# A change to a kernel

A Trainium2 kernel in Tile. Each change is traced through the code before it is run; then its result is given, and at the end why.

## The reference

~~~python
import math
import jax, jax.numpy as jnp
from jax import lax
import numpy as np
D_MODEL = 2048
BATCH = 1
SEQ = 512
DEPTH = 2
D_FOURIER = D_MODEL // 2
FOURIER_GROUPS = 8
FOURIER_GROUP_DIM = D_FOURIER // FOURIER_GROUPS
V_HEAD_DIM = 128
D_ATTN = D_MODEL // 2
N_HEADS = D_ATTN // V_HEAD_DIM
QK_NOPE_DIM = 128
QK_ROPE_DIM = 64
QK_HEAD_DIM = QK_NOPE_DIM + QK_ROPE_DIM
Q_LORA_RANK = D_MODEL // 4
KV_LORA_RANK = D_MODEL // 8
D_MIX = D_FOURIER + D_ATTN
IN_SPLITS = (D_FOURIER, D_FOURIER, Q_LORA_RANK, KV_LORA_RANK, QK_ROPE_DIM, D_ATTN)
D_IN = sum(IN_SPLITS)
ROPE_THETA = 10000.0
Q_BLOCK = 128
NORM_EPS = 1e-6
DEEPNORM_ALPHA = (2 * DEPTH) ** 0.25
DEEPNORM_BETA = (8 * DEPTH) ** -0.25
kernel_name = "hybrid_fnet_mla_deepnorm_adaln"
def _layernorm(x, g=None, b=None):
    xf = x.astype(jnp.float32)
    mu = jnp.mean(xf, axis=-1, keepdims=True)
    var = jnp.mean(jnp.square(xf - mu), axis=-1, keepdims=True)
    y = (xf - mu) * lax.rsqrt(var + NORM_EPS)
    if g is not None:
        y = y * g.astype(jnp.float32) + b.astype(jnp.float32)
    return y.astype(x.dtype)
def _rmsnorm(x, g):
    xf = x.astype(jnp.float32)
    y = xf * lax.rsqrt(jnp.mean(jnp.square(xf), axis=-1, keepdims=True) + NORM_EPS)
    return (y * g.astype(jnp.float32)).astype(x.dtype)
def _rope_tables(positions, dtype):
    inv_freq = ROPE_THETA ** (-jnp.arange(0, QK_ROPE_DIM, 2, dtype=jnp.float32) / QK_ROPE_DIM)
    ang = positions.astype(jnp.float32)[..., None] * inv_freq
    return jnp.cos(ang).astype(dtype), jnp.sin(ang).astype(dtype)
def _apply_rope(x, cos, sin):
    x1, x2 = jnp.split(x, 2, axis=-1)
    return jnp.concatenate([x1 * cos - x2 * sin, x2 * cos + x1 * sin], axis=-1)
def _fourier_mix(u, w_fmix):
    B, S, _ = u.shape
    ug = u.reshape(B, S, FOURIER_GROUPS, FOURIER_GROUP_DIM).astype(jnp.float32)
    f = jnp.real(jnp.fft.fftn(ug, axes=(1, 3), norm="ortho")).astype(u.dtype)
    y = jnp.einsum("bsgc,gcd->bsgd", f, w_fmix)
    return y.reshape(B, S, D_FOURIER)
def _mla_attention(q_nope, q_rope, k_nope, k_rope, v):
    B, S, H, _ = q_nope.shape
    nb = S // Q_BLOCK
    scale = 1.0 / math.sqrt(QK_HEAD_DIM)
    qn = q_nope.reshape(B, nb, Q_BLOCK, H, QK_NOPE_DIM).transpose(1, 0, 2, 3, 4)
    qr = q_rope.reshape(B, nb, Q_BLOCK, H, QK_ROPE_DIM).transpose(1, 0, 2, 3, 4)
    def block(args):
        qn_b, qr_b = args
        s = (jnp.einsum("bqhd,bkhd->bhqk", qn_b, k_nope)
             + jnp.einsum("bqhr,bkr->bhqk", qr_b, k_rope)).astype(jnp.float32) * scale
        p = jax.nn.softmax(s, axis=-1).astype(v.dtype)
        return jnp.einsum("bhqk,bkhd->bqhd", p, v)
    o = lax.map(block, (qn, qr))
    return o.transpose(1, 0, 2, 3, 4).reshape(B, S, H * V_HEAD_DIM)
def setup_inputs(seed: int = 0) -> dict:
    key = jax.random.key(seed)
    ks = jax.random.split(key, 16)
    f32 = jnp.float32
    x = jax.random.normal(ks[0], (BATCH, SEQ, D_MODEL), f32)
    c = jax.random.normal(ks[1], (BATCH, D_MODEL), f32)
    offs = jax.random.randint(ks[2], (BATCH, 1), 0, SEQ, dtype=jnp.int32)
    positions = (jnp.arange(SEQ, dtype=jnp.int32)[None, :] + offs).astype(jnp.int32)
    w_ada = jax.random.normal(ks[3], (DEPTH, D_MODEL, 3 * D_MODEL), f32) * D_MODEL ** -0.5
    b_ada = 0.02 * jax.random.normal(ks[4], (DEPTH, 3 * D_MODEL), f32)
    w_in = jax.random.normal(ks[5], (DEPTH, D_MODEL, D_IN), f32) * D_MODEL ** -0.5
    q_norm = 1.0 + 0.02 * jax.random.normal(ks[6], (DEPTH, Q_LORA_RANK), f32)
    w_q_b = jax.random.normal(ks[7], (DEPTH, Q_LORA_RANK, N_HEADS * QK_HEAD_DIM), f32) * Q_LORA_RANK ** -0.5
    kv_norm = 1.0 + 0.02 * jax.random.normal(ks[8], (DEPTH, KV_LORA_RANK), f32)
    w_kv_b = jax.random.normal(ks[9], (DEPTH, KV_LORA_RANK, N_HEADS * (QK_NOPE_DIM + V_HEAD_DIM)), f32) * KV_LORA_RANK ** -0.5
    w_fmix = jax.random.normal(ks[10], (DEPTH, FOURIER_GROUPS, FOURIER_GROUP_DIM, FOURIER_GROUP_DIM), f32) * FOURIER_GROUP_DIM ** -0.5
    w_out = jax.random.normal(ks[11], (DEPTH, D_MIX, D_MODEL), f32) * (D_MIX ** -0.5 * DEEPNORM_BETA)
    ln_g = 1.0 + 0.02 * jax.random.normal(ks[12], (DEPTH, D_MODEL), f32)
    ln_b = 0.02 * jax.random.normal(ks[13], (DEPTH, D_MODEL), f32)
    return {"x": x, "c": c, "positions": positions, "w_ada": w_ada, "b_ada": b_ada,
            "w_in": w_in, "q_norm": q_norm, "w_q_b": w_q_b, "kv_norm": kv_norm,
            "w_kv_b": w_kv_b, "w_fmix": w_fmix, "w_out": w_out, "ln_g": ln_g, "ln_b": ln_b}
def reference(x, c, positions, w_ada, b_ada, w_in, q_norm, w_q_b, kv_norm, w_kv_b,
              w_fmix, w_out, ln_g, ln_b):
    B, S, D = x.shape
    cos, sin = _rope_tables(positions, x.dtype)
    cos_q, sin_q = cos[:, :, None, :], sin[:, :, None, :]
    c_act = jax.nn.silu(c)
    split_pts = list(np.cumsum(IN_SPLITS)[:-1])
    for l in range(DEPTH):
        mod = c_act @ w_ada[l] + b_ada[l]
        shift, scale, gate = jnp.split(mod, 3, axis=-1)
        h = _layernorm(x) * (1.0 + scale[:, None, :]) + shift[:, None, :]
        p = h @ w_in[l]
        u_f, z_f, cq, ckv, k_r, z_a = jnp.split(p, split_pts, axis=-1)
        y_f = _fourier_mix(u_f, w_fmix[l]) * jax.nn.silu(z_f)
        q = (_rmsnorm(cq, q_norm[l]) @ w_q_b[l]).reshape(B, S, N_HEADS, QK_HEAD_DIM)
        q_nope, q_rope = q[..., :QK_NOPE_DIM], _apply_rope(q[..., QK_NOPE_DIM:], cos_q, sin_q)
        kv = (_rmsnorm(ckv, kv_norm[l]) @ w_kv_b[l]).reshape(B, S, N_HEADS, QK_NOPE_DIM + V_HEAD_DIM)
        k_nope, v = kv[..., :QK_NOPE_DIM], kv[..., QK_NOPE_DIM:]
        k_rope = _apply_rope(k_r, cos, sin)
        y_a = _mla_attention(q_nope, q_rope, k_nope, k_rope, v) * jax.nn.silu(z_a)
        y = jnp.concatenate([y_f, y_a], axis=-1) @ w_out[l]
        x = _layernorm(DEEPNORM_ALPHA * x + gate[:, None, :] * y, ln_g[l], ln_b[l])
    return x
_drawn_inputs = setup_inputs
def setup_inputs(seed=0):
    import zlib
    import numpy as np
    out = dict(_drawn_inputs(seed))
    spreads = {}
    factors = {'b_ada': 7.037, 'q_norm': 8.0, 'w_q_b': 4.681, 'kv_norm': 8.0}
    for name, (base, spread) in spreads.items():
        noise = np.random.default_rng([zlib.crc32(name.encode()), seed]).standard_normal(out[name].shape)
        drawn = base * np.exp(spread * noise) if base else spread * noise
        out[name] = __import__('jax').numpy.asarray(drawn.astype(out[name].dtype))
    for name, factor in factors.items():
        out[name] = (out[name] * factor).astype(out[name].dtype)
    return out
~~~

## The kernel

This version passes the check below. Parts that the changes do not touch are left out, as marked.

~~~python
import math
from contextlib import ExitStack
import concourse.bass as bass
import concourse.tile as tile
from concourse import mybir
from concourse.masks import make_identity
from concourse._compat import with_exitstack
F32 = mybir.dt.float32
F32R = mybir.dt.float32r
I32 = mybir.dt.int32
AF = mybir.ActivationFunctionType
ALU = mybir.AluOpType
# ... lines 13 to 15 left out
P = 128
S = 512
D = 2048
NT = S // P
NK = D // P
H = 8
G = 8
DEPTH = 2
DIN = 3904
U0, Z0, CQ0, CKV0, ZA0 = 0, 1024, 2048, 2560, 2880
# ... lines 26 to 44 left out
class Stream:
# ... lines 46 to 48 left out
    def ahead(self, raw, conv):
        self.ar, self.ac = raw, conv
    def add(self, u):
        self.units.append(u)
    def next(self):
        self.start(1)
        self.pos += 1
        return self.units[self.pos - 1].out
    def start(self, extra=0):
        i, n = self.pos, len(self.units) if self.limit is None else self.limit
        for j in range(i, min(n, i + extra + self.ac)):
            self.units[j].conv()
        for j in range(i, min(n, i + extra + self.ar)):
            self.units[j].load()
@with_exitstack
def trunk_kernel(ctx: ExitStack, tc: tile.TileContext, x, c, positions, w_ada, b_ada, w_in, q_norm,
                 w_q_b, kv_norm, w_kv_b, w_fmix, w_out, ln_g, ln_b, dft, chan, invf, odds, out):
# ... lines 66 to 77 stand in the diff
    wrp = ctx.enter_context(tc.tile_pool(name="wrp", bufs=3))
    acp = ctx.enter_context(tc.tile_pool(name="acp", bufs=2))
    bp = ctx.enter_context(tc.tile_pool(name="bp", bufs=35))
    adp = ctx.enter_context(tc.tile_pool(name="adp", bufs=6))
    t2p = ctx.enter_context(tc.tile_pool(name="t2p", bufs=9))
    smp = ctx.enter_context(tc.tile_pool(name="smp", bufs=4))
# ... lines 84 to 90 left out
    def big(shape, dt=F32R):
        return bp.tile(shape, dt, tag="b", name=nm("b"))
    def wraw(shape):
        return wrp.tile(shape, F32, tag="wr", name=nm("wr"))
    def t2(shape, dt=F32):
        return t2p.tile(shape, dt, tag="t2", name=nm("t2"))
# ... lines 97 to 100 left out
    def pm():
        return psm.tile([P, 512], F32, tag="pm", name=nm("pm"))
    def f(ap):
        return ap.bitcast(F32)
    def split(hi, lo, src):
        A.copy(hi, src)
        V.tensor_tensor(lo, src, f(hi), op=ALU.subtract)
    def mm3(o, lh, ll, rh, rl, first, last):
        PE.matmul(o, lh, rh, start=first, stop=False)
        PE.matmul(o, lh, rl, start=False, stop=False)
        PE.matmul(o, ll, rh, start=False, stop=last)
# ... lines 112 to 122 left out
    for tb in range(NT):
# ... lines 124 to 131 left out
    odd = const.tile([1, 258], F32R, name="odd")
# ... lines 133 to 139 left out
    def rsqrt_eps(dst, src, n, tag, mul=1.0):
        t = sm(n, tag + "_v")
        V.tensor_scalar(t, src, mul, EPS, op0=ALU.mult, op1=ALU.add)
        GP.tensor_tensor(dst, t, mhalf[:, :n], op=ALU.pow)
    pv = pm()
    PE.transpose(out=pv[:, :108], in_=vec, identity=ident[:108, :108])
# ... lines 146 to 152 left out
    modT = [const.tile([P, 48], F32, name=f"modT{l}") for l in range(DEPTH)]
    def ada_load(l, r, nr, pieces):
# ... lines 155 to 159 left out
        for c0, n in pieces:
            (GP if l == 1 and c0 >= 32 * P else SP).dma_start(t[:, :, o:o + n],
# ... lines 162 to 164 left out
    def ada_finish(l, red, c0, n, parts):
        m, b = (t.rearrange("p (a k) -> p a k", k=16)[:, c0 // 16:c0 // 16 + parts, c0 % 16:c0 % 16 + n]
                for t in (modT[l], vecT[:, 48 * l:48 * l + 48]))
        V.tensor_tensor(m, red.rearrange("p (a k) -> p a k", a=parts), b, op=ALU.add)
    def ada_tiles(l, pieces):
        nr = 1024 // sum(n for _, n in pieces)
        t = []
        for r0 in range(0, NK, nr):
            if r0 == 12:
# ... lines 174 to 180 stand in the diff
        two = 2 if w <= 512 else 1
        acc = acp.tile([P, 1024], F32, tag="acc", name=nm("acc"))[:, :two * w].rearrange("p (a n) -> p a n", a=two)
        for r0 in range(0, NK, nr):
            t = tiles[r0 // nr] if tiles else ada_load(l, r0, nr, pieces)
            for r in range(r0, r0 + nr):
                a = acc[:, r % two]
                if r < two:
                    V.tensor_scalar(a, t[:, r - r0], cact[:, r:r + 1], None, op0=ALU.mult)
                else:
                    V.scalar_tensor_tensor(out=a, in0=t[:, r - r0], scalar=cact[:, r:r + 1], in1=a,
                                           op0=ALU.mult, op1=ALU.add)
            if r0 + nr < NK:
                yield
        def finish():
            red = sm(8, 'red')
            for i in range(0, w // P, 4 // two):
                ps = pm()
                n = min(4 // two, w // P - i)
                for j in range(n):
                    for a in range(two):
                        o = (j * two + a) * P
                        PE.transpose(out=ps[:, o:o + P], in_=acc[:, a, (i + j) * P:(i + j + 1) * P], identity=ident)
                V.tensor_reduce(red[:, i:i + n], ps[:, :n * two * P].rearrange("p (j q) -> p j q", j=n),
                                axis=AX.X, op=ALU.add)
            ada_finish(l, red[:, :w // P], *cols)
            if cols[0] == 40:
                ps = pm()
                PE.transpose(out=ps[0:16, 0:P], in_=modT[l][:, 32:48], identity=ident)
# ... lines 209 to 214 stand in the diff
        for e in list(late):
            if steps is not None:
                e[0] -= steps
            if steps is None or e[0] <= 0:
                late.remove(e)
                e[1]()
    def pairs(k0, nk):
        return [(k, min(2, k0 + nk - k)) for k in range(k0, k0 + nk, 2)]
    STEPS = [(sum(SZ[:i]), n) for i, n in enumerate(SZ)]
    def first_blocks(k, nk):
        return ([(k * P, nk * P), (D + k * P, nk * P)],
                (k, nk, 2))
    def chunks(nk):
        return [min(4, nk - i) for i in range(0, nk, 4)]
    def background():
        for k0, nk in STEPS[1:]:
# ... lines 231 to 238 left out
    bg = background()
    stop = [False]
    credit = [0.0]
    def bg_step(n):
        finish_late(1)
        credit[0] += n
        while credit[0] >= 0.999:
            credit[0] -= 1.0
            if not stop[0]:
                stop[0] = next(bg, False)
# ... lines 249 to 274 left out
        V.tensor_tensor(nmr, nmean, rstd, op=ALU.mult)
# ... lines 276 to 278 left out
        ps = pm()
        for tb in range(NT):
# ... lines 281 to 283 left out
    def make_h(l, src, k):
        t = t2([P, S])
        A.activation(t, src, AF.Identity, scale=modT[l][:, 16 + k:17 + k], bias=modT[l][:, k:k + 1])
        hk = big([P, 2, S])
        split(hk[:, 0], hk[:, 1], t)
        return hk
    for tb in range(NT):
        normalise(xt[tb])
    def dense(src, row0, col0, n, nr=2):
        def load():
            t = wraw([P, nr, n])
            SP.dma_start(t, src[row0:row0 + nr * P, col0:col0 + n].rearrange("(r p) c -> p r c", p=P))
            return t
        def conv(t):
            h, l = big([P, nr, n]), big([P, nr, n])
            split(h, l, t)
            return h, l
# ... lines 301 to 312 stand in the diff
            V.tensor_tensor(e[:, :, 1:64], c[:, :, 1:64], c[:, :, 127:64:-1], op=ALU.add)
            V.tensor_tensor(w[:, 520:1024].rearrange("p (g c) -> p g c", c=63), c[:, :, 1:64], c[:, :, 127:64:-1],
                            op=ALU.subtract)
            A.copy(e[:, :, 0], c[:, :, 0])
            A.copy(w[:, 512:520], c[:, :, 64])
            split(hi, lo, w)
            r = orow[:, k:k + 1]
            if k == 0:
                xacc[0] = acp.tile([P, 1024], F32, tag="acc", name=nm("xacc"))
                V.tensor_scalar(xacc[0][:, :520], w[:, :520], r, None, op0=ALU.mult)
            else:
                V.scalar_tensor_tensor(out=xacc[0][:, :520], in0=w[:, :520], scalar=r, in1=xacc[0][:, :520],
                                       op0=ALU.mult, op1=ALU.add)
            return hi, lo
        return Unit(load, conv)
# ... lines 328 to 332 left out
        A.activation(hi, src, AF.Copy, scale=g)
        V.scalar_tensor_tensor(out=lo, in0=src, scalar=g, in1=f(hi), op0=ALU.mult, op1=ALU.subtract)
    def wq_unit(l, h0, nh, off, n):
        def load():
            t = wraw([P, 4, nh, n])
            for k in range(4):
                SP.dma_start(t[:, k], w_q_b[l, k * P:(k + 1) * P, :].rearrange(
                    "p (h c) -> p h c", c=192)[:, h0:h0 + nh, off:off + n])
            return t.rearrange("p k h c -> p k (h c)")
        def conv(t):
            s = [big([P, 2, 2, nh * n]) for _ in range(2)]
            for k in range(4):
                scaled(s[k // 2][:, 0, k % 2], s[k // 2][:, 1, k % 2], t[:, k], gcol(l, k))
            return lambda a, k: s[k // 2][:, a, k % 2]
        return Unit(load, conv)
    def wkv_unit(l, h0):
        def load():
            t = wraw([P, 2, 512])
            SP.dma_start(t, w_kv_b[l, :, h0 * 256:h0 * 256 + 512].rearrange("(k p) c -> p k c", p=P))
            return t
        def conv(t):
            s = [big([P, 2, 512]) for _ in range(2)]
            for k in range(2):
                scaled(s[k][:, 0], s[k][:, 1], t[:, k], kcol(l, k))
            return lambda a, k: s[k][:, a].rearrange("p (h s c) -> p h s c", h=2, s=2)
# ... lines 358 to 368 stand in the diff
                st.add(dense(src, k2 * 256, c0, n))
    for l in range(DEPTH):
# ... lines 371 to 380 stand in the diff
                st.add(fold_unit(w_in[l], k))
            add_groups(w_in[l], [ZF[1], CQ, CKV])
            for k2 in range(8):
                if k2 in (0, 4):
                    st.add(wq_unit(l, k2, 4, 128, 64))
                st.add(dense(w_in[l], k2 * 256, *ZA[1]))
        for h0 in range(0, H, 2):
            st.add(wkv_unit(l, h0))
            st.add(wq_unit(l, h0, 2, 0, 128))
        add_groups(w_out[l], [(c0, 512) for c0 in range(0, D, 512)])
        ends.append(len(st.units))
    def tm_half(banks, w, act, k0, n, first, last, tbs=range(NT)):
        wh, wl = w
        nr = wh.shape[1]
        for tb in tbs:
            ts = slice(tb * P, (tb + 1) * P)
            for i in range(nr):
                a = act[k0 + i]
                mm3(banks[tb][:, :n], a[:, 0, ts], a[:, 1, ts], wh[:, i], wl[:, i],
                    first and i == 0, last and i == nr - 1)
    def fm_half(banks, w, act, k0, first, last):
        wh, wl = w
        nr = wh.shape[1]
        for j in range(4):
            js = slice(j * P, (j + 1) * P)
            for i in range(nr):
# ... lines 407 to 436 stand in the diff
        cw, nq, dt = [[None, None], [None, None]], [], []
        cc = big([P, 2, P], F32)
        GP.dma_start(cc, chan.rearrange("a p c -> p a c"))
        wf = big([P, G, P], F32)
        SP.dma_start(wf, w_fmix[l].rearrange("g m d -> m g d"))
        for hf in range(2):
            for a in range(3):
                lhs = big([P, P], F32)
                if a < 2:
                    for d in range(2):
                        V.tensor_copy(lhs[:, d * 64:d * 64 + 64], cc[:, a, 0:64])
                else:
                    V.tensor_copy(lhs, cc[:, 0, 64:65].broadcast_to([P, P]))
                ps = pm()
# ... lines 451 to 482 left out
        V.tensor_scalar(turns, turns, MAGIC, None, op0=ALU.subtract)
# ... lines 484 to 487 left out
        A.activation(cos_t, ang, AF.Sin, scale=0.5)
        V.tensor_tensor(cos_t, cos_t, cos_t, op=ALU.mult)
        V.tensor_scalar(cos_t, cos_t, -2.0, 1.0, op0=ALU.mult, op1=ALU.add)
        return cos_t, sin_t
    xT = []
    def make_xT(k0, k1):
        for k in range(k0, k1, 2):
# ... lines 495 to 498 left out
            for i in range(2):
                A.copy(t[:, i], transposed(xt, k + i))
            xT.append(t)
# ... lines 502 to 504 left out
    st.units[0].conv()
    st.units[1].load()
    make_xT(2, XE)
    for _ in ada(0, pieces0, cols0, tiles0):
        pass
    st.units[1].conv()
    finish_late()
    h = [None] * NK
    for k in range(SZ[0]):
# ... lines 514 to 519 stand in the diff
        for i in range(2):
            for x in range(2):
                o = (i * 2 + x) * P
                PE.transpose(out=ps[:, o:o + P], in_=xh[p + 2 * x][k // 8][:, ((k + i) % 8) * P:][:, :P],
                             identity=ident)
        for i in range(2):
            m = k + i
            A.activation(t[:, i].rearrange("p x t -> p (x t)"), ps[:, i * 256:i * 256 + 256], AF.Identity,
                         scale=modT[1][:, 16 + m:17 + m], bias=modT[1][:, m:m + 1])
        V.tensor_tensor(v[:, :, 0], t[:, :, 0], t[:, :, 1], op=ALU.add)
        V.tensor_tensor(v[:, :, 1], t[:, :, 0], t[:, :, 1], op=ALU.subtract)
        if p == 0:
            A.copy(orow[:, k:k + 2], v[:, :, 1, 0])
# ... lines 533 to 539 left out
    cw = dt = xh = None
    hold = [None]
    early = []
    for l in range(DEPTH):
        sums = {}
        def tm_group(g, work=lambda: None, ada=0):
            banks = [pa() for _ in range(NT)]
# ... lines 547 to 552 left out
        def first_group():
            banks = [pa() for _ in range(4)]
            def part(w, k0, p, last):
                wh, wl = w
                for j in range(4):
                    js = slice(j * P, (j + 1) * P)
# ... lines 559 to 571 left out
            for k2 in range(NE, 8):
                fm_half(banks, st.next(), h, k2 * 2, False, k2 == 7)
            return banks
        def fm_group(work=lambda: None, ada=0):
            banks = [pa() for _ in range(4)]
            for k2 in range(8):
                fm_half(banks, st.next(), h, k2 * 2, k2 == 0, k2 == 7)
                bg_step(ada)
                if k2 < 7:
# ... lines 581 to 626 stand in the diff
                wh, wl = st.next()
                for p in range(2):
                    es, os_ = slice(p * P, p * P + P), slice(256 + p * P, 256 + p * P + P)
                    for bank, ts, cs in ((e[p], es, slice(256, 520)), (b[p], es, slice(0, 256)),
                                         (o[p], os_, slice(520, 1024))):
                        mm3(bank[:, :cs.stop - cs.start], h[k][:, 0, ts], h[k][:, 1, ts], wh[:, cs], wl[:, cs],
                            k == 0, k == NK - 1)
            un = big([P, 2, 2, 2, P])
            GP.memset(f(un), 0.0)
            ue, uo = [], []
            for p in range(2):
                t = big([P, 2, 512])
                split(t[:, 0, 256:512], t[:, 1, 256:512], e[p][:, 0:256])
                split(un[:, 0, p, 0, 120:128], un[:, 0, p, 1, 120:128], e[p][:, 256:264])
                ue.append(t)
            for p in range(2):
                t = big([P, 2, 8, 64])
                split(t[:, 0, :, 1:64], t[:, 1, :, 1:64], o[p][:, :504].rearrange("p (g c) -> p g c", c=63))
                for a in range(2):
                    V.memset(f(t[:, a, :, 0]), 0.0)
                uo.append(t.rearrange("p a g c -> p a (g c)"))
            for p in range(2):
                split(ue[p][:, 0, 0:256], ue[p][:, 1, 0:256], b[p][:, 0:256])
            onesr = t2([P, P], F32R)
            V.memset(f(onesr), 1.0)
            xa = big([P, 1024])
            xl = big([P, 1024])
            split(xa[:, :520], xl[:, :520], xacc[0][:, :520])
            xr = big([1, 2, 512])
            for c0, c1 in ((0, 256), (256, 520)):
                ps = pm()
                PE.matmul(ps[:, :c1 - c0], onesr, xa[:, c0:c1], start=True, stop=False)
                PE.matmul(ps[:, :c1 - c0], onesr, xl[:, c0:c1], start=False, stop=True)
                split(xr[0:1, 0, c0:c0 + 256], xr[0:1, 1, c0:c0 + 256], ps[0:1, 0:256])
                if c1 == 520:
                    split(un[0:1, 1, 0, 0, 120:128], un[0:1, 1, 0, 1, 120:128], ps[0:1, 256:264])
            return ue, uo, un, xr
        def fourier_folded(u):
            ue, uo, un, xr = u
            def cosines(dst, kk, rr, n):
                ps = pm()
                for k in range(2):
                    mm3(ps[:, 0:258], kk[k][0], kk[k][1], dt[k][:, 0, 0:258], dt[k][:, 1, 0:258], k == 0, False)
                for a in range(2):
                    PE.matmul(ps[:, 0:258], rr[a], odd, start=False, stop=a == 1)
                split(dst[:, 0, 0:n], dst[:, 1, 0:n], ps[:, 0:n])
            an = big([P, 2, S])
            cosines(an, [(un[:, 0, k, 0], un[:, 0, k, 1]) for k in range(2)], [un[0:1, 1, 0, a] for a in range(2)], 258)
            yield
            for b in range(4):
                bs = slice(b * P, b * P + P)
                at = big([P, 2, S])
                cosines(at, [(ue[k][:, 0, bs], ue[k][:, 1, bs]) for k in range(2)], [xr[0:1, a, bs] for a in range(2)], 257)
                ps = pm()
                for k in range(2):
                    mm3(ps[:, 0:256], uo[k][:, 0, bs], uo[k][:, 1, bs], dt[k][:, 0, 256:512], dt[k][:, 1, 256:512],
                        k == 0, k == 1)
                split(at[:, 0, 257:512], at[:, 1, 257:512], ps[:, 1:256])
                yield
                yf.append(big([P, 2, S], F32))
                for i in range(2):
                    g = 2 * b + i
                    y = yf[-1][:, i]
                    gs = slice((g % 4) * P, (g % 4) * P + P)
                    c, s_, n = cw[0][g // 4], cw[1][g // 4], nq[g // 4]
                    pp, pq = pm(), pm()
                    mm3(pp[:, 0:258], c[:, 0, gs], c[:, 1, gs], at[:, 0, 0:258], at[:, 1, 0:258], True, False)
                    mm3(pp[:, 0:258], n[:, 0, gs], n[:, 1, gs], an[:, 0, 0:258], an[:, 1, 0:258], False, True)
                    mm3(pq[:, 0:256], s_[:, 0, gs], s_[:, 1, gs], at[:, 0, 256:512], at[:, 1, 256:512], True, True)
                    ev = t2([P, 258])
                    A.copy(ev, pp[:, 0:258])
                    V.tensor_tensor(y[:, 1:256], ev[:, 1:256], pq[:, 1:256], op=ALU.subtract)
                    V.tensor_tensor(y[:, 257:512], ev[:, 1:256], pq[:, 1:256], op=ALU.add)
                    V.tensor_copy(y[:, 0:257:256], ev[:, 0:257:256])
                    yield
        def gates():
            for j in range(8):
                sz = t2([P, S])
                SP.dma_start(sz, szd[H + j])
                yj = yf[j // 2][:, j % 2]
                V.tensor_tensor(yj, yj, sz, op=ALU.mult)
                yield
        def unfolded(banks, dst):
            for j in range(4):
                t, z = t2([P, S]), t2([P, S])
                A.copy(t, banks[j])
                V.tensor_tensor(z[:, 0:256], t[:, 0:256], t[:, 256:512], op=ALU.add)
                V.tensor_tensor(z[:, 256:512], t[:, 0:256], t[:, 256:512], op=ALU.subtract)
                A.activation(z, z, AF.Silu, scale=0.5)
                SP.dma_start(szd[dst + j], z)
        def runner(gen, n=1):
            def run():
                for _ in range(n):
                    next(gen, None)
            return run
# ... lines 722 to 739 stand in the diff
                for tb in range(2):
                    b = t2([P, S])
                    A.copy(b[:, :nt], src[tb + 2][:, :nt])
                    V.tensor_tensor(p[tb], src[tb][:, :nt], b[:, :nt], op=ALU.add)
                    V.tensor_tensor(p[tb + 2], src[tb][:, :nt], b[:, :nt], op=ALU.subtract)
            half = 0.5 if l else 1.0
            ssq = sm(4, 'ssq')
            for tb in range(NT):
                junk = t2([P, 512])
                A.activation(junk[:, :n], p[tb][:, :n], AF.Square, accum_out=ssq[:, tb:tb + 1])
            rstd = sm(4, 'rrstd')
            rsqrt_eps(rstd, ssq, 4, 'rms', half * half / n)
            for tb in range(NT):
                V.tensor_scalar(p[tb][:, :n], p[tb][:, :n], rstd[:, tb:tb + 1], half, op0=ALU.mult, op1=ALU.mult)
# ... lines 754 to 790 left out
        def latent_q(src):
            p = latent(src, 512, 512)
            yield
            cq.extend(to_feat(p, k) for k in range(4))
        def latent_kv(src):
            p = latent(src, 256, 320)
            kb = rotary_key(p)
            yield
            ckv.extend(to_feat(p, k) for k in range(2))
            yield
            krs.append(transposed_key(kb))
        y = []
        qrs, vs, qs, ks = {}, {}, {}, {}
        def rotary_queries(n):
            pending = []
            for i, (hh, tb) in enumerate((hh, tb) for hh in range(0, H, 4) for tb in range(NT)):
# ... lines 807 to 832 left out
                def transposes(qb=qb, qr=qr, ts=ts):
                    pt = pm()
# ... lines 835 to 906 left out
        def weighted(hd, qh, pts):
# ... lines 908 to 916 left out
            if qh == 1:
                yg = t2([P, S])
                V.tensor_tensor(yg, py, sz, op=ALU.mult)
                t = big([P, 2, S])
                split(t[:, 0], t[:, 1], yg)
                y.append(t)
        def spill(zg, zs):
            for j in range(4):
                SP.dma_start(szd[zg * 4 + j], zs[j])
        if l == 0:
            for step, (k0, nk) in enumerate(STEPS):
                final = k0 + nk == NK
                if step > 0:
# ... lines 930 to 953 stand in the diff
                    s_ = [sums[g][tb // 2][:, tb % 2] for tb in range(NT)]
                    for tb in range(NT):
                        if k0 == 0:
                            A.copy(s_[tb], banks[tb][:, :n])
                        else:
                            V.tensor_tensor(s_[tb], s_[tb], banks[tb][:, :n], op=ALU.add)
                    return s_
                if step == 0:
# ... lines 962 to 1003 stand in the diff
            with tc.issue_after(hold[0]):
                banks = fm_group(ada=G0)
            unfolded(banks, H)
            cw, nq, dt = folded_constants(1)
            st.ahead(4, 2)
            fb = fourier_folded(u_pass())
            unfolded(fm_group(runner(fb, FW)), H + 4)
            drain(fb)
            gt = gates()
            lq = latent_q(tm_group(CQ, runner(gt)))
            drain(gt)
            next(lq)
            lkv = latent_kv(tm_group(CKV, runner(lq), G1))
            next(lkv)
            rq = rotary_queries(1)
# ... lines 1019 to 1021 left out
            next(rq)
            unfolded(fm_group(last, G1), 4)
            drain(lkv)
        project(0)
        drain(rq)
        todo = [(hd, qh) for hd in range(H) for qh in range(2)]
        es, pts = {}, {}
        for i in range(len(todo) + WL):
            if i < len(todo):
                hd, qh = todo[i]
                if l == 0:
                    bg_step(AP)
                es[i] = scores(hd, qh)
                if qh == 1 and hd % 2 == 0 and hd + 2 < H:
# ... lines 1036 to 1043 stand in the diff
            if 0 <= i - WL:
                weighted(*todo[i - WL], pts.pop(i - WL))
        st.limit = ends[l]
        rt = [[None, None] for _ in range(NT)]
        stats = [bns() for _ in range(NT)]
        lgb = {}
        def residual(g, tb, bank, gb):
            r = rt[tb][g // 2][:, (g % 2) * 512:(g % 2) * 512 + 512]
            V.tensor_tensor(bank, bank, gb, op=ALU.mult)
            V.scalar_tensor_tensor(out=r, in0=r, scalar=ALPHA, in1=bank, op0=ALU.mult, op1=ALU.add)
            V.bn_stats(stats[tb][:, g], r)
        def finish_rows(tb):
# ... lines 1056 to 1058 left out
            n = 512 if l == 1 and tb == NT - 1 else 1024
            for c0 in range(0, D, n):
                j, cs = c0 // 1024, slice(c0 % 1024, c0 % 1024 + n)
                t = rt[tb][j][:, cs]
                V.scalar_tensor_tensor(out=t, in0=t, scalar=mv[:, 0:1], in1=lgb[0][j][:, cs],
                                       op0=ALU.subtract, op1=ALU.mult)
                V.scalar_tensor_tensor(out=t, in0=t, scalar=rstd, in1=lgb[1][j][:, cs], op0=ALU.mult, op1=ALU.add,
                                       accum_out=sums[:, j:j + 1] if l == 0 else None)
                if l == 0:
                    GP.dma_start(xs[ts, c0:c0 + n], t)
                else:
                    SP.dma_start(out[0, ts, c0:c0 + n], t)
            if l == 0:
                normalise(rt[tb], sums if tb != ROWS[-1] else None)
# ... lines 1073 to 1079 stand in the diff
                for k2 in range(8):
                    tm_half(banks, st.next(), y, k2 * 2, 512, k2 == 0, k2 == 7)
                    if g == 0:
                        tb, j = k2 // 2, k2 % 2
                        rt[tb][j] = big([P, 1024], F32)
                        SP.dma_start(rt[tb][j], (x[0] if l == 0 else xs)[tb * P:(tb + 1) * P,
# ... lines 1086 to 1094 stand in the diff
            else:
                if l == 0:
                    while not stop[0]:
                        bg_step(1)
                    finish_late()
                banks = [pa() for _ in range(NT)]
                for k2 in range(KO):
                    tm_half(banks, st.next(), y, k2 * 2, 512, k2 == 0, False)
                ws = [st.next() for _ in range(KO, 8)]
                for i, src in enumerate((ln_g, ln_b)):
                    lgb[i] = [adp.tile([P, 1024], F32, tag='ada', name=nm('lgb')) for _ in range(2)]
                    for j in range(2):
                        SP.dma_start(lgb[i][j], src[l:l + 1, j * 1024:(j + 1) * 1024].broadcast_to([P, 1024]))
                for tb in ROWS if l == 0 else range(NT):
# ... lines 1109 to 1127 left out
def _shape_constants():
# ... lines 1129 to 1138 left out
    chan = (np.stack([np.cos(b), np.sin(b)]) / 256.0).astype(np.float32)
# ... lines 1140 to 1142 left out
def kernel(**inputs):
# ... lines 1144 to 1156 left out
    for name, a in given.items():
        arrays[f"in_{name}_dram"] = a
        args.append(nc.dram_tensor(f"in_{name}_dram", a.shape, _mybir.dt.from_np(a.dtype), kind="ExternalInput").ap())
    for i, (shape, dtype) in enumerate(_OUTS):
        dt = _mybir.dt.from_np(_np.dtype(dtype))
        args.append(nc.dram_tensor(f"out_{i}_dram", shape, dt, kind="ExternalOutput").ap())
# ... lines 1163 to 1169 left out
~~~

## The check

Each version is built for the chip and then run in the instruction-level simulator with its race detector on. The run must end, and the outputs must be finite and agree with the reference within bounds. A version can fail by a data race, a semaphore race, a deadlock, NaN or inf, wrong values, a read of memory that it has not written, or a refusal by the build. The simulator fills memory that was never written with NaN and refuses most reads of bytes that still belong to an earlier tile. Tile gives a tile its slot at its first write; tiles of one tag take their slots in the order in which the code first writes them, while other ready work may be reordered; a deadlock over slots is found when the kernel is built.

## Change 1, to the kernel above

~~~diff
--- before.py
+++ after.py
@@ -66,12 +66,12 @@
     nc = tc.nc
     SZ = [1, 2, 3, 4, 6]
     LEADS = [0.5, 0.6, 0.7, 0.5, 0.5]
-    ZP, ZL, AP, CP, G0, G1 = 0.5, 1.0, 1.0, 1.4, 0.8, 1.6
+    ZP, ZL, AP, CP, G0, G1 = 0.3, 0.5, 1.2, 2.3, 0.8, 1.6
     DL0, DLY = 2, 3
     KO = 2
     NE, HA = 5, 2
     ROWS, LR = [0, 2, 1, 3], 600
-    FW, UAH = 2, 6
+    FW, UAH, UA0, YS = 2, 6, 4, 4
     XE, RN0, PL, WL = 8, 2, 1, 2
     V, A, GP, PE, SP = nc.vector, nc.scalar, nc.gpsimd, nc.tensor, nc.sync
     const = ctx.enter_context(tc.tile_pool(name="const", bufs=1))
@@ -174,7 +174,7 @@
                 st.units[0].load()
             t.append(ada_load(l, r0, nr, pieces))
         return t
-    late = []
+    late, gates_done = [], []
     def ada(l, pieces, cols, tiles=None):
         w = sum(n for _, n in pieces)
         nr = 1024 // w
@@ -209,6 +209,7 @@
                 row = t2([16, P])
                 A.copy(row, ps[0:16, 0:P])
                 SP.dma_start(gated[l:l + 1, :].rearrange("l (j q) -> (l j) q", q=P), row)
+                gates_done.append(l)
         late.append([DL0 if l == 0 and pieces[0][0] == SZ[0] * P else DLY, finish])
         yield
     def finish_late(steps=None):
@@ -301,12 +302,14 @@
         return Unit(load, conv)
     orow = const.tile([P, NK], F32, name="orow")
     xacc = [None]
-    def fold_unit(src, k):
+    def fold_unit(src, k, act=None):
         def load():
             t = wraw([P, 1024])
             SP.dma_start(t, src[k * P:(k + 1) * P, U0:U0 + 1024])
             return t
         def conv(t):
+            if act is not None:
+                h[k] = act(k)
             w, hi, lo = big([P, 1024], F32), big([P, 1024]), big([P, 1024])
             c = t.rearrange("p (g c) -> p g c", c=P)
             e = w[:, 0:512].rearrange("p (g c) -> p g c", c=64)
@@ -358,11 +361,11 @@
         return Unit(load, conv)
     st = Stream(4, 2)
     ends = []
-    CQ, CKV, UA, UB = (CQ0, 512), (CKV0, 320), (U0, 512), (U0 + 512, 512)
+    CQ, CKV = (CQ0, 512), (CKV0, 320)
     ZF = [(Z0, 512), (Z0 + 512, 512)]
     ZA = [(ZA0, 512), (ZA0 + 512, 512)]
-    FIRST = [UA, UB, CQ, CKV] + ZF + ZA
-    LAST = [UA, CQ, CKV, UB] + ZF + ZA
+    FIRST = [CQ, CKV] + ZF + ZA
+    LAST = [CQ, CKV] + ZA + ZF
     def add_groups(src, groups):
         for c0, n in groups:
             for k2 in range(8):
@@ -371,10 +374,12 @@
         if l == 0:
             for k0, nk in STEPS:
                 for g in FIRST if k0 + nk < NK else LAST:
-                    for i, (k, n) in enumerate(pairs(k0, nk)):
-                        if k0 + nk == NK and g == ZA[1] and i in (0, 4 // RN0):
-                            st.add(wq_unit(l, 4 * (i > 0), 4, 128, 64))
+                    for k, n in pairs(k0, nk):
                         st.add(dense(w_in[l], k * P, *g, n))
+            for k in range(NK):
+                st.add(fold_unit(w_in[l], k, lambda k: first_eo(k)))
+            for k in range(2):
+                st.add(wq_unit(l, 4 * k, 4, 128, 64))
         else:
             add_groups(w_in[l], [ZA[0], ZF[0]])
             for k in range(NK):
@@ -407,30 +412,10 @@
                 a = act[k0 + i]
                 mm3(banks[j], wh[:, i, js], wl[:, i, js], a[:, 0], a[:, 1],
                     first and i == 0, last and i == nr - 1)
-    def fourier_weights(l):
-        cw, dt = [[None, None], [None, None]], []
-        cc = big([P, 2, P], F32)
-        GP.dma_start(cc, chan.rearrange("a p c -> p a c"))
-        wf = big([P, G, P], F32)
-        SP.dma_start(wf, w_fmix[l].rearrange("g m d -> m g d"))
-        for hf in range(2):
-            for a in range(2):
-                ps = pm()
-                PE.matmul(ps, cc[:, a], wf[:, hf * 4:hf * 4 + 4].rearrange("p g d -> p (g d)"),
-                          start=True, stop=True)
-                t = big([P, 2, 512])
-                split(t[:, 0], t[:, 1], ps)
-                cw[a][hf] = t
-        for k in range(2):
-            t = big([P, 2, S])
-            for a in range(2):
-                GP.dma_start(t[:, a], dft[a, k * P:(k + 1) * P, :])
-            dt.append(t)
-        return cw, dt
     def folded_constants(l):
         def keep(shape, dt=F32R):
             n[0] += 1
-            if n[0] <= 6:
+            if n[0] <= (6 if l else 4):
                 return adp.tile(shape, dt, tag="ada", name=nm("fc"))
             return big(shape, dt)
         n = [0]
@@ -514,6 +499,15 @@
         h[k] = make_h(0, xT[k // 2][:, k % 2], k)
     st.start()
     make_xT(XE, NK)
+    def first_eo(k):
+        t, v = t2([P, S]), t2([P, S])
+        A.activation(t, xT[k // 2][:, k % 2], AF.Identity, scale=modT[0][:, 16 + k:17 + k], bias=modT[0][:, k:k + 1])
+        V.tensor_tensor(v[:, 0:256], t[:, 0:256], t[:, 256:512], op=ALU.add)
+        V.tensor_tensor(v[:, 256:512], t[:, 0:256], t[:, 256:512], op=ALU.subtract)
+        A.copy(orow[:, k:k + 1], v[:, 256:257])
+        hk = big([P, 2, S])
+        split(hk[:, 0], hk[:, 1], v)
+        return hk
     def pair_h(p, k):
         ps = pm()
         t, v = t2([P, 2, 2, P]), t2([P, 2, 2, P])
@@ -581,46 +575,6 @@
                     work()
             return banks
         yf = []
-        def fourier(ug, u):
-            for j in range(4):
-                js = slice(j * P, (j + 1) * P)
-                ps, pt = pm(), pm()
-                for k in range(2):
-                    mm3(ps[:, 0:258], u[k][:, 0, js], u[k][:, 1, js], dt[k][:, 0, 0:258], dt[k][:, 1, 0:258],
-                        k == 0, False)
-                for a in range(2):
-                    PE.matmul(ps[:, 0:258], u[2][0:1, a, js], odd, start=False, stop=a == 1)
-                for k in range(2):
-                    mm3(pt[:, 0:256], u[2 + k][:, 0, js], u[2 + k][:, 1, js], dt[k][:, 0, 256:512],
-                        dt[k][:, 1, 256:512], k == 0, k == 1)
-                at = big([P, 2, S])
-                split(at[:, 0, 0:257], at[:, 1, 0:257], ps[:, 0:257])
-                split(at[:, 0, 257:512], at[:, 1, 257:512], pt[:, 1:256])
-                yield
-                if j % 2 == 0:
-                    yf.append(big([P, 2, S], F32))
-                y = yf[-1][:, j % 2]
-                cwt, swt = cw[0][ug], cw[1][ug]
-                pp, pq = pm(), pm()
-                mm3(pp[:, 0:258], cwt[:, 0, js], cwt[:, 1, js], at[:, 0, 0:258], at[:, 1, 0:258], True, True)
-                mm3(pq[:, 0:256], swt[:, 0, js], swt[:, 1, js], at[:, 0, 256:512], at[:, 1, 256:512], True, True)
-                ev = t2([P, 258])
-                A.copy(ev, pp[:, 0:258])
-                V.tensor_tensor(y[:, 1:256], ev[:, 1:256], pq[:, 1:256], op=ALU.subtract)
-                V.tensor_tensor(y[:, 257:512], ev[:, 1:256], pq[:, 1:256], op=ALU.add)
-                V.tensor_copy(y[:, 0:257:256], ev[:, 0:257:256])
-                yield
-        def folded(src):
-            u = [None] * 4
-            for k in range(2):
-                b, e, o = t2([P, S]), t2([P, S]), t2([P, S])
-                A.copy(b, src[k + 2])
-                V.tensor_tensor(e, src[k], b, op=ALU.add)
-                V.tensor_tensor(o, src[k], b, op=ALU.subtract)
-                for i, v in ((k, e), (k + 2, o)):
-                    u[i] = big([P, 2, 512])
-                    split(u[i][:, 0], u[i][:, 1], v)
-            return u
         def u_pass():
             e, o, b = [pa(), pa()], [pa(), pa()], [pm(), pm()]
             for k in range(NK):
@@ -722,18 +676,14 @@
         def drain(gen):
             for _ in gen:
                 pass
-        def gate_f(zg, zs):
-            for j in range(4):
-                y = yf[zg * 2 + j // 2][:, j % 2]
-                V.tensor_tensor(y, y, zs[j], op=ALU.mult)
-        def silu(banks, dst=None):
-            zs = [t2([P, S]) if dst is None else dst[j] for j in range(4)]
-            for j in range(4):
-                A.activation(zs[j], banks[j], AF.Silu)
-            return zs
         def latent(src, n, nt):
-            if l == 0:
+            if l == 0 and nt == 320:
                 p = src
+            elif l == 0:
+                t = [big([P, 2, nt], F32) for _ in range(2)]
+                p = [t[tb // 2][:, tb % 2] for tb in range(NT)]
+                for tb in range(NT):
+                    A.copy(p[tb], src[tb])
             else:
                 t = [big([P, 2, nt], F32) for _ in range(2)]
                 p = [t[tb % 2][:, tb // 2] for tb in range(NT)]
@@ -930,24 +880,22 @@
                     finish_late()
                 for k in range(k0, k0 + nk) if step else ():
                     h[k] = make_h(0, xT[k // 2][:, k % 2], k)
-                if final:
-                    cw, dt = fourier_weights(0)
                 left = [0 if final else float(sum(NK // (1024 // (256 * n)) for n in chunks(STEPS[step + 1][1])))]
-                pace = left[0] / (8.0 * len(pairs(k0, nk)) * LEADS[step])
+                pace = left[0] / (6.0 * len(pairs(k0, nk)) * LEADS[step])
                 def k_group(g, banks, work=lambda: None):
                     n = g[1]
-                    k00, k01 = (0, NK) if g == UA else (k0, k0 + nk)
+                    k00, k01 = (0, NK) if g == CQ else (k0, k0 + nk)
                     for k, nr in pairs(k0, nk):
                         w = st.next()
                         p_ = min(pace, left[0])
                         left[0] -= p_
-                        bg_step(p_ if p_ > 0 else ZL if final else ZP)
+                        bg_step(p_ if p_ > 0 else 0 if g == LAST[-1] and final else ZL if final else ZP)
                         if g in ZF or g in ZA:
                             fm_half(banks, w, h, k, k == k00, k + nr == k01)
                         else:
                             tm_half(banks, w, h, k, n, k == k00, k + nr == k01)
                         work()
-                    if g == UA:
+                    if g == CQ:
                         return banks
                     if k0 == 0:
                         sums[g] = [big([P, 2, n], F32) for _ in range(2)]
@@ -962,42 +910,35 @@
                     keep = [pa() for _ in range(NT)]
                 if not final:
                     for i, g in enumerate(FIRST):
-                        k_group(g, keep if g == UA else [pm() for _ in range(NT)])
+                        k_group(g, keep if g == CQ else [pm() for _ in range(NT)])
                         if step == 0 and i == 3:
                             cos_t, sin_t = rotary_tables()
                     continue
                 def pas():
                     return [pa() for _ in range(NT)]
-                def pieces(gen, then=iter(())):
-                    def run():
-                        next(then, None)
-                        for _ in range(2):
-                            next(gen, None)
-                    return run
-                fa = fourier(0, folded(k_group(UA, keep)))
-                pq = k_group(CQ, [pm() for _ in range(NT)])
-                pkv = k_group(CKV, pas(), pieces(fa))
-                lq = latent_q(pq)
+                lq = latent_q(k_group(CQ, keep))
                 next(lq)
-                ub = k_group(UB, pas(), pieces(fa, lq))
-                drain(fa)
-                lkv = latent_kv(pkv)
+                lkv = latent_kv(k_group(CKV, pas(), runner(lq)))
                 next(lkv)
-                fb = fourier(1, folded(ub))
-                for i, g in enumerate(ZF):
-                    zs = k_group(g, pas(), pieces(fb, lkv))
-                    silu(zs, zs)
-                    if i == 0:
-                        gate_f(0, zs)
+                for i, (g, dst) in enumerate(zip(LAST[2:], (0, 1, 2, 3))):
+                    if i == 3:
+                        finish_late()
+                        st.ahead(4, UA0)
+                    zs = k_group(g, pas(), runner(lkv) if i == 0 else lambda: None)
+                    for j in range(4):
+                        A.activation(zs[j], zs[j], AF.Silu)
+                    spill(dst, zs)
+                drain(lkv)
+                cw, nq, dt = folded_constants(0)
+                u = u_pass()
+                st.ahead(4, 2)
+                fb, rq = fourier_folded(u), rotary_queries(1)
+                for i in range(8):
+                    next(fb, None)
+                    next(rq, None)
+                    next(fb, None)
                 drain(fb)
-                gate_f(1, zs)
-                rq = rotary_queries(RN0)
-                for i, g in enumerate(ZA):
-                    zs = k_group(g, pas(), runner(rq) if i else lambda: None)
-                    silu(zs, zs)
-                    spill(i, zs)
-                    if i == 0:
-                        next(rq)
+                gt = gates()
         else:
             unfolded(first_group(), 0)
             st.ahead(4, UAH)
@@ -1036,8 +977,10 @@
                     project(hd + 2)
             if 0 <= i - PL < len(todo):
                 pts[i - PL] = probs_T(es.pop(i - PL))
-            if i < 4:
-                for k in range(2 * i, 2 * i + 2):
+            next(gt, None)
+            next(gt, None)
+            if YS <= i < YS + 4:
+                for k in range(2 * (i - YS), 2 * (i - YS) + 2):
                     t = big([P, 2, S])
                     split(t[:, 0], t[:, 1], yf[k // 2][:, k % 2])
                     y.insert(k, t)
@@ -1073,7 +1016,7 @@
         for g in range(4):
             gs = slice(g * 512, (g + 1) * 512)
             gb = t2([P, 512])
-            if l == 0 or g > 0:
+            if g > 0:
                 SP.dma_start(gb, gated[l:l + 1, gs].broadcast_to([P, 512]))
             if g < 3:
                 banks = [pa() for _ in range(NT)]
@@ -1086,9 +1029,12 @@
                                                                          j * 1024:(j + 1) * 1024])
                     if l == 0 or g == 0:
                         bg_step(CP)
-                if l == 1 and g == 0:
-                    drain(bg)
-                    finish_late()
+                if g == 0:
+                    while l not in gates_done:
+                        if stop[0]:
+                            finish_late()
+                        else:
+                            bg_step(1)
                     SP.dma_start(gb, gated[l:l + 1, gs].broadcast_to([P, 512]))
                 for tb in range(NT):
                     residual(g, tb, banks[tb], gb)
~~~

### Trace

**Step 1, inventory.**
- Constants: background pacing (`ZP, ZL, AP, CP`) changes; `UA0, YS` appear.
- `gates_done` is a host list appended in `finish` when `cols[0] == 40`.
- `fold_unit` gains `act`, writing `h[k]`, with tag `b` and `t2` tiles.
- `FIRST`/`LAST` lose the U groups; the stream gets 16 fold units and two `wq_unit`s for layer 0.
- `fourier_weights`, `fourier`, `folded`, `gate_f`, `silu` go; `folded_constants` keeps 4 tiles in `adp` for layer 0.
- `first_eo` is added. `latent` copies CQ out of PSUM.
- The final step of layer 0 is rewritten; `gates` now serves both layers.
- `y` insertion moves to i = 4..7; the `gated` read moves after the g = 0 matmuls.

**Step 2, stream order.** Units for steps 0..3 follow `FIRST` = CQ, CKV, ZF0, ZF1, ZA0, ZA1, and the consumer iterates `FIRST`. The final step adds `LAST` = CQ, CKV, ZA0, ZA1, ZF0, ZF1. The consumer calls CQ, CKV, then `LAST[2:]`. Then come 16 folds (`u_pass` calls `st.next()` once per k), two `wq_unit`s, then wkv and wq pairs. The fourier generator takes no unit, so `rotary_queries` meets its own two. The order agrees.

**Step 3, does `h[k] = act(k)` destroy an operand still in use?** The final step has k0 = 10, nk = 6, so three pairs per group. With `ahead(4, 2)`, the last unit of the third gate group converts two ahead, both dense. `ahead(4, UA0)` comes before the last group: its unit 0 reaches folds 0 and 1, unit 2 reaches folds 0..3. They replace h[0..3], while the group reads h[10..15]. In `u_pass`, trip k = 6 converts fold 10, after the group's matmuls were emitted on the old tile. The list entry changes, the old tile's dependencies stay. `first_eo` is reached through a lambda called only after its definition.

**Step 4, is the folded content right?** `first_eo` puts sums of tokens t and t+256 in columns 0..255 and differences in 256..511. `u_pass` reads `es = p*P..` and `os_ = 256 + p*P..`: same layout. `orow[:, k]` takes column 256, difference token 0, as `pair_h` takes `v[:, :, 1, 0]` at p = 0. It is written before `r = orow[:, k:k+1]` is read. The removed `folded` used the same unhalved sum and difference, and `chan` carries the same 1/256, so the scale holds. Modulation columns 0..31 of `modT[0]` are finished because all of h was built from them.

**Step 5, CQ in PSUM.** `k00, k01 = (0, NK) if g == CQ`: start comes at k = 0 only, stop at k+nr = 16, in four `keep` banks, one per token block. Each is [P, 512], one bank, one group. In between, other groups use `pm()`. At the end `A.copy(p[tb], src[tb])` evacuates all four; `pas()` for CKV then waits for those reads under the tracked dependencies. The CKV path keeps `p = src` with SBUF sums. `runner(lq)` runs on three pairs, so `cq` is filled; `runner(lkv)` then has three trips for `ckv` and `krs`, followed by a drain.

**Step 6, gates in DRAM.** The zip assigns ZA0, ZA1, ZF0, ZF1 to 0..3, so `spill` writes `szd[0..7]` for attention and `szd[8..15]` for Fourier. `gates` reads `szd[H + j]`, 8..15. Layer 0 applies plain Silu; only `unfolded` needs 0.5. Two `next(gt, None)` per trip do eight gates in i = 0..3. Insertion begins at i = 4, after them.

**Step 7, the order of `y`.** With WL = 2, attention tiles append at i = 3, 5, 7. At i = 4, f0 and f1 go in front of a0; at i = 5, f2 and f3 go to indices 2 and 3, then a1 is appended; at i = 7, f6 and f7 precede a2. The final order is f0..f7, a0..a7.

**Step 8, accumulators (`acp`, two slots).** `xacc` opens at fold 0. Before that `finish_late()` empties `late`, and the last group uses `bg_step(0 ...)`, because final `left` is 0 and `g == LAST[-1] and final` holds. No new background step follows until after `u_pass`. At most one half-done `acc` plus `xacc` are live: two slots. In `adp`, layer 0 holds four constants, with two slots left for background loads.

**Step 9, the new wait loop for gates.** Layer 0: background runs until its 40-column finish appends 0, then the DMA reads `gated`. The write is emitted before the read, which the old early read needed pacing for. Layer 1: if `stop[0]` were still true with undone background work, `finish_late()` would spin for ever. The reset of `stop` is not among the printed lines; `fm_group(ada=G0)` and G1 in layer 1 advance the generator only if `stop` is cleared, so a live generator is the reading the code supports. When it is exhausted, `next(bg, False)` gives False and each `bg_step(1)` counts the late entry down to its finish.

**Step 10, tag `b`, 35 slots.** The pool of `xT` stands in omitted lines; take the worse case, `b`. At the constants, xT[2..7] are 6 (xT[0] and xT[1] were read by folds 0..3), `cq` 4, `ckv` 2, the key 1, folds 0..3 hold 12 (`hk`, `hi`, `lo`). Constants add `cc`, `wf`, one `lhs` and four kept tiles, 7. That is 32; a sum tile or h of the last group is released by matmuls and spills that need no new `b` slot. In `u_pass` each trip that converts a fold frees at least three and takes three plus a passing `w`. Afterwards: weights ahead up to 8, latents 7, constants 4, `ue`, `uo`, `xr` 5, `an` 1, `at` 1 or 2, `yf` up to 4, rotary outputs unknown. That is about 31 before the rotary outputs, and the two rope weight pairs fall away as `rotary_queries` proceeds. The size of the latter's tiles is not printed, so the margin is small and not provable.

**Step 11, other operands.** `first_eo` uses ScalarE and VectorE on SBUF tiles with all partitions starting at 0. `A.copy(p[tb], src[tb])` reads PSUM, which the Trainium skill's PSUM page permits for ScalarE. GpSimd gets no PSUM operand. `fourier_folded` yields 13 times against 16 calls plus a drain.

**Step 12, weighing.** No certain fault was found. The largest risk is a slot deadlock in tag `b` during the interleaved `fb`/`rq` loop, then the layer 1 wait loop if `stop` is not reset. The riskiest new access is `h[k] = act(k)` during the last gate group; `st.ahead(4, UA0)` placed at i == 3 limits it to h[0..3]. The forecast is a pass.

Verdict before the run: it passes the check (chance of passing: 69 in 100).

### Result

The version passed the check. It also gave the right result on a Trainium2 chip.

## Why change 1 passed

A near version produced NaN or inf:

~~~text
NonfiniteError: gated_131 has 65536 nan elements, 100%
~~~

From that version to this one:

~~~diff
--- before.py
+++ after.py
@@ -175,5 +175,5 @@
             t.append(ada_load(l, r0, nr, pieces))
         return t
-    late = []
+    late, gates_done = [], []
     def ada(l, pieces, cols, tiles=None):
         w = sum(n for _, n in pieces)
@@ -210,4 +210,5 @@
                 A.copy(row, ps[0:16, 0:P])
                 SP.dma_start(gated[l:l + 1, :].rearrange("l (j q) -> (l j) q", q=P), row)
+                gates_done.append(l)
         late.append([DL0 if l == 0 and pieces[0][0] == SZ[0] * P else DLY, finish])
         yield
@@ -1016,5 +1017,5 @@
             gs = slice(g * 512, (g + 1) * 512)
             gb = t2([P, 512])
-            if l == 0 or g > 0:
+            if g > 0:
                 SP.dma_start(gb, gated[l:l + 1, gs].broadcast_to([P, 512]))
             if g < 3:
@@ -1029,7 +1030,10 @@
                     if l == 0 or g == 0:
                         bg_step(CP)
-                if l == 1 and g == 0:
-                    drain(bg)
-                    finish_late()
+                if g == 0:
+                    while l not in gates_done:
+                        if stop[0]:
+                            finish_late()
+                        else:
+                            bg_step(1)
                     SP.dma_start(gb, gated[l:l + 1, gs].broadcast_to([P, 512]))
                 for tb in range(NT):
~~~

The easiest place to break is the load of `gated` into `gb`. The row is written to DRAM only inside `finish`, by `SP.dma_start(gated[l:l + 1, :]...)`, and when that is emitted depends on how far the background generator has been paced. The change moves the pacing constants and drops most of the background credit in the rewritten final step, so the write can come later in program order than before.

The near version still had `if l == 0 or g > 0:` in front of the load, so layer 0 read `gated` before the g = 0 matmuls. Its message, `gated_131 has 65536 nan elements, 100%`, counts 128 x 512, the size of one `[P, 512]` broadcast: the whole read found unwritten DRAM. Likely this is the layer 0, g = 0 load, since the differing lines move exactly that one; the message does not name the group.

In this version `if g > 0:` leaves g = 0 to the later load, and `while l not in gates_done:` runs `bg_step(1)` or `finish_late()` until `finish` has appended `l`. The append follows the `SP.dma_start` of the row, so the write precedes every read of that layer in program order, and Tile orders the pair. The rule comes from the code and the simulator's NaN fill.

The trace in hindsight. The forecast was right. Step 9 decided it: it names the write before the read and the pacing on which the early read relied, though it does not spell out the NaN.

Step 8 says "No new background step follows until after `u_pass`"; none is printed in that stretch, so it stands. Step 10 gives "35 slots" correctly, but its sums rest on left-out lines, including the pool of `xT` and the rotary tiles; the pass settles that the build found no slot deadlock. Step 9's doubt about the reset of `stop` also rested on left-out lines; the build ended, so the loop did not spin. Step 12 ranked a slot deadlock first and the layer 1 wait loop second, and named `h[k] = act(k)` as the riskiest new access; it does not list the `gated` read among the risks.

To carry over. When a change alters the pacing of background work that emits a DRAM write, check that every read of that buffer is emitted after the write by a condition on the write itself, as `gates_done` does here.
